# A change to a kernel

A Trainium2 kernel in Tile for eight cores. Each change is traced through the code before it is run; then its result is given, and at the end why.

## The inputs

From the reference program:

~~~python
D_MODEL = 1024
BATCH = 1
SEQ = 256
DEPTH = 2
CHUNK = 64
N_A = DEPTH // 2
N_B = DEPTH - N_A
N_DENSE = (DEPTH + 1) // 2
N_MOE = DEPTH // 2
CONV_WIDTH = 31
HEAD_DIM = 64
N_HEADS = D_MODEL // HEAD_DIM
N_KV_HEADS = 4
GROUP = N_HEADS // N_KV_HEADS
WINDOW_CHUNKS = 2
NUM_BUCKETS = 32
MAX_DISTANCE = 128
D_FF = 2816
N_EXPERTS = 8
TOP_K = 2
D_FF_EXPERT = 3584
EPS = 1e-6
kernel_name = "yoco_conformer_swa_sink_moe"
_drawn_inputs = setup_float32
def setup_float32(seed: int = 0) -> dict:
    key = jax.random.key(0)
    ks = jax.random.split(key, 32)
    f32 = jnp.float32
    def nrm(k, shape, fan_in):
        return jax.random.normal(k, shape, f32) * (fan_in ** -0.5)
    def gain(k, shape):
        return jnp.ones(shape, f32) + 0.01 * jax.random.normal(k, shape, f32)
    def small(k, shape, scale=0.01):
        return scale * jax.random.normal(k, shape, f32)
    D = D_MODEL
    return {
        "x": jax.random.normal(ks[0], (BATCH, SEQ, D), f32),
        "norm_mix_g": gain(ks[1], (DEPTH, D)),
        "norm_ffn_g": gain(ks[2], (DEPTH, D)),
        "conv_pw1_w": nrm(ks[3], (N_A, D, 2 * D), D),
        "conv_pw1_b": small(ks[4], (N_A, 2 * D)),
        "conv_dw_w": nrm(ks[5], (N_A, CONV_WIDTH, D), CONV_WIDTH),
        "conv_dw_b": small(ks[6], (N_A, D)),
        "conv_ln_g": gain(ks[7], (N_A, D)),
        "conv_ln_b": small(ks[8], (N_A, D)),
        "conv_pw2_w": nrm(ks[9], (N_A, D, D), D),
        "conv_pw2_b": small(ks[10], (N_A, D)),
        "kv_norm_g": gain(ks[11], (D,)),
        "w_k": nrm(ks[12], (D, N_KV_HEADS * HEAD_DIM), D),
        "w_v": nrm(ks[13], (D, N_KV_HEADS * HEAD_DIM), D),
        "w_q": nrm(ks[14], (N_B, D, N_HEADS * HEAD_DIM), D),
        "attn_sinks": small(ks[15], (N_B, N_HEADS), 0.5),
        "w_o": nrm(ks[16], (N_B, N_HEADS * HEAD_DIM, D), N_HEADS * HEAD_DIM),
        "rel_bias": small(ks[17], (NUM_BUCKETS, N_HEADS), 0.5),
        "ffd_w_gate": nrm(ks[18], (N_DENSE, D, D_FF), D),
        "ffd_w_up": nrm(ks[19], (N_DENSE, D, D_FF), D),
        "ffd_w_down": nrm(ks[20], (N_DENSE, D_FF, D), D_FF),
        "moe_router_w": nrm(ks[21], (N_MOE, D, N_EXPERTS), D),
        "moe_router_b": small(ks[22], (N_MOE, N_EXPERTS)),
        "moe_w_gate": nrm(ks[23], (N_MOE, N_EXPERTS, D, D_FF_EXPERT), D),
        "moe_w_up": nrm(ks[24], (N_MOE, N_EXPERTS, D, D_FF_EXPERT), D),
        "moe_w_down": nrm(ks[25], (N_MOE, N_EXPERTS, D_FF_EXPERT, D), D_FF_EXPERT),
        "final_norm_g": gain(ks[26], (D,)),
    }
def setup_float32(seed=0):
    import zlib
    import numpy as np
    out = dict(_drawn_inputs(seed))
    spreads = {}
    factors = {'kv_norm_g': 8.0,
     'attn_sinks': 64.0,
     'final_norm_g': 31.468,
     'conv_ln_b': 2.895,
     'moe_router_b': 8.0}
    for name, (base, spread) in spreads.items():
        noise = np.random.default_rng([zlib.crc32(name.encode()), seed]).standard_normal(out[name].shape)
        drawn = base * np.exp(spread * noise) if base else spread * noise
        out[name] = __import__('jax').numpy.asarray(drawn.astype(out[name].dtype))
    for name, factor in factors.items():
        out[name] = (out[name] * factor).astype(out[name].dtype)
    return out
def setup_inputs():
    return {k: jnp.asarray(v).astype(jnp.bfloat16) for k, v in setup_float32(0).items()}
~~~

## The kernel

This version passes the check below. Parts that the changes do not touch are left out, as marked.

~~~python
from contextlib import ExitStack
import concourse.bass as bass
from concourse import mybir
BF = mybir.dt.bfloat16
F32 = mybir.dt.float32
U32 = mybir.dt.uint32
ALU = mybir.AluOpType
AF = mybir.ActivationFunctionType
AX = mybir.AxisListType
E8 = ("core_a", "core_b", "hbm")
E4 = ("core_a", "core_b")
EPS = 1e-6
PREF = 10
DENSE = 3
PRE = 3
GROUPS = [list(range(8))]
BUCKET_RUNS = [
    (15, 0, 37), (14, 37, 64), (13, 64, 82), (12, 82, 96), (11, 96, 105), (10, 105, 112), (9, 112, 116),
    (8, 116, 120), (7, 120, 121), (6, 121, 122), (5, 122, 123), (4, 123, 124), (3, 124, 125), (2, 125, 126),
    (1, 126, 127), (0, 127, 128), (17, 128, 129), (18, 129, 130), (19, 130, 131), (20, 131, 132),
    (21, 132, 133), (22, 133, 134), (23, 134, 135), (24, 135, 139), (25, 139, 143), (26, 143, 150),
    (27, 150, 159), (28, 159, 173), (29, 173, 191),
]
def input_shard_spec():
    return {
        "conv_dw_w": (None, None, E8),
        "conv_dw_b": (None, E8),
# ... lines 28 to 45 left out
def kernel(tc, ins, outs):
    nc = tc.nc
    out = outs[0][0]
    with ExitStack() as st:
        cp = st.enter_context(tc.sbuf_pool(name="const", bufs=1))
        dw = st.enter_context(tc.sbuf_pool(name="dense", bufs=1))
        wp = st.enter_context(tc.sbuf_pool(name="moew", bufs=PREF + DENSE))
        ap = st.enter_context(tc.sbuf_pool(name="acts", bufs=1))
        tp = st.enter_context(tc.sbuf_pool(name="tmp", bufs=2))
        pp = st.enter_context(tc.psum_pool(name="ps", bufs=2))
        dp = st.enter_context(tc.tile_pool(name="dram", bufs=1, space=bass.MemoryType.DRAM))
        ET = mybir.EngineType
        with tc.manual_schedule(engines={ET.PE, ET.DVE, ET.Activation, ET.SP, ET.Pool}):
            body(tc, nc, ins, out, cp, dw, wp, ap, tp, pp, dp)
def body(tc, nc, ins, out, cp, dw, wp, ap, tp, pp, dp):
    V, S, G, T = nc.vector, nc.scalar, nc.gpsimd, nc.tensor
    cur = {}
    def open_next():
        if not cur["stages"]:
            return
        name, make = cur["stages"].pop(0)
        dsts = make()
        cc = tc.collective(replica_groups=GROUPS, shared_outs=[d[:] for d in dsts], sems=len(dsts), stream=name)
        cur.update(cc=cc, h=cc.__enter__(), dsts=dsts, n=0)
    def send(src, pattern, kind="repeat"):
        h, dst, sem = cur["h"], cur["dsts"][cur["n"]], cur["h"].sems[cur["n"]]
        inc = h.remote_dma_broadcast_einops(dst[:], src, remote_sem=sem, **{kind: pattern})
        h.wait_inc(sem, inc, acquire=[dst[:]])
        cur["n"] += 1
        if cur["n"] == len(cur["dsts"]):
            cur["cc"].__exit__(None, None, None)
            open_next()
        return dst
    def by8(t):
        return t[:].rearrange_multi_partition("(q j) f -> q j f", j=8)
    def halves(shape, dt, name, tags=None):
        return lambda: [ap.tile(shape, dt, name=f"{name}{k}", tag=tags[k] if tags else f"{name}{k}") for k in range(2)]
    def rec_tiles():
        return [ap.tile([128, 8, W], BF, name=f"rec{n}", tag=("A21", "rec1", "rec2")[n]) for n, W in enumerate((128, 64, 64))]
    cur["stages"] = [
        ("cs", halves([128, 8, 2], F32, "csA")),
        ("v", halves([128, 8, 128], BF, "vT", ("A20", "A21"))),
        ("x1", halves([128, 8, 128], BF, "x1T", ("A30", "A31"))),
        ("act", halves([128, 8, 384], BF, "actT", ("DG", "A0"))),
        ("x2", halves([128, 8, 128], BF, "x2T", ("A20", "A21"))),
        ("o", halves([128, 8, 128], BF, "oA", ("A30", "A31"))),
        ("xp", halves([128, 8, 81], F32, "xp")),
        ("rec", rec_tiles),
        ("out", lambda: [ap.tile([128, 8, 256], BF, name="oall", tag="A1")]),
    ]
    AG = "R p f -> S p R f"
    CH = "R q j f -> S (R q) j f"
    def psum(tag, dt=F32, n=512):
        return pp.tile([128, n], dt, name=f"ps_{tag}", tag=tag)
    H = range(2)
    sync = nc.sync.dma_start
    pool_dma = nc.gpsimd.dma_start
    x = ins["x"][0]
    X = ap.tile([128, 2, 1024], BF, name="X", tag="A0")
    VA = ap.tile([32, 128], BF, name="VA")
    VB = ap.tile([12, 128], BF, name="VB")
    VC = ap.tile([2, 128], BF, name="VC")
    GN = ap.tile([128, 4, 8], BF, name="GN")
    relb = ap.tile([32, 2], BF, name="relb")
    sync(out=VA[0:31, :], in_=ins["conv_dw_w"][0])
    sync(out=GN[:, 0:2, :], in_=ins["norm_mix_g"].rearrange("l (p j) -> p l j", j=8))
    sync(out=VA[31:32, :], in_=ins["conv_dw_b"][:, :])
    for kt in H:
        sync(out=X[:, kt, :], in_=x[kt * 128:(kt + 1) * 128, :])
    pid = nc.sync.partition_id()
    D = [wp.tile([128, 8, 512], BF, name=f"D{n}", tag="w")[:].rearrange("p a b -> p (a b)") for n in range(DENSE)]
    W1 = D[0][:, 0:2048].rearrange("p (j h n) -> p j h n", j=8, h=2)
    W2 = D[0][:, 2048:3072].rearrange("p (j n) -> p j n", j=8)
    WK, WV = (D[0][:, c:c + 512].rearrange("p (j n) -> p j n", j=8) for c in (3072, 3584))
    WG, WU = (d[:, 0:2816].rearrange("p (j n) -> p j n", j=8) for d in D[1:])
    WQ, WO = (d[:, 2816:3840].rearrange("p (j n) -> p j n", j=8) for d in D[1:])
    w1v = ins["conv_pw1_w"][0].rearrange("(p j) n -> p j n", p=128)
    for h in (1, 0):
        for q in H:
            sync(out=W1[:, 4 * q:4 * q + 4, h, :], in_=w1v[:, 4 * q:4 * q + 4, bass.ds(pid * 128 + h * 1024, 128)])
    sync(out=VC[0:1, :], in_=ins["conv_pw1_b"][0:1, bass.ds(pid * 128, 128)])
    sync(out=VC[1:2, :], in_=ins["conv_pw1_b"][0:1, bass.ds(pid * 128 + 1024, 128)])
    sync(out=VB[11:12, :], in_=ins["norm_ffn_g"][1:2, bass.ds(pid * 128, 128)])
    io8 = ap.tile([128, 8], F32, name="io8")
    G.iota(io8[:], pattern=[[1, 8]], base=0, channel_multiplier=0, allow_small_or_imprecise_dtypes=True)
    pidf = ap.tile([128, 1], F32, name="pidf")
    sync(out=pidf[:], in_=io8[:, bass.ds(pid, 1)])
    WR = dw.tile([128, 8], BF, name="WR")
    rbs = ap.tile([128, 8], BF, name="rbs")
    BR = ap.tile([128, 2, 129], BF, name="BR")
    sinkb = ap.tile([128, 1], BF, name="sinkb")
    gf4 = ap.tile([4, 256], BF, name="gf4")
    def small_loads(n):
        if n == 0:
# ... lines 140 to 143 left out
            pool_dma(out=VB[0:8, :], in_=ins["norm_ffn_g"][1].rearrange("(a b) -> a b", b=128))
        else:
            pool_dma(out=GN[:, 2, :], in_=ins["norm_ffn_g"][0].rearrange("(p j) -> p j", j=8))
            pool_dma(out=GN[:, 3, :], in_=ins["kv_norm_g"][:].rearrange("(p j) -> p j", j=8))
# ... lines 148 to 152 left out
    xo = ap.tile([128, 2, 128], BF, name="xo")
    sync(out=xo[:], in_=x.rearrange("(k p) c -> p k c", p=128)[:, :, bass.ds(pid * 128, 128)])
    for q in range(2):
        sync(out=W2[:, 4 * q:4 * q + 4, :], in_=ins["conv_pw2_w"][0].rearrange("(p j) n -> p j n", p=128)[:, 4 * q:4 * q + 4, :])
    for t, nm_ in ((WG, "ffd_w_gate"), (WU, "ffd_w_up")):
        for q in range(8):
            sync(out=t[:, q, :], in_=ins[nm_][0].rearrange("(p j) n -> p j n", p=128)[:, q, :])
    for q in H:
        sync(out=WQ[:, 4 * q:4 * q + 4, :], in_=ins["w_q"][0].rearrange("(p j) n -> p j n", p=128)[:, 4 * q:4 * q + 4, :])
    for t, nm_ in ((WK, "w_k"), (WV, "w_v")):
        sync(out=t, in_=ins[nm_].rearrange("(p j) n -> p j n", p=128))
    WKV = dw.tile([128, 8, 2, 64], BF, name="WKV")
    WD = dw.tile([128, 3, 8, 128], BF, name="WD")
    V.memset(WD[0:32, 2, :, :], 0.0)
    wdv = ins["ffd_w_down"][0].rearrange("(r q) n -> q r n", q=352)
    for q in range(4):
        for i in H:
            sync(out=WD[:, i, 2 * q:2 * q + 2, :], in_=wdv[i * 128:i * 128 + 128, 2 * q:2 * q + 2, :])
        sync(out=WD[32:128, 2, 2 * q:2 * q + 2, :], in_=wdv[256:352, 2 * q:2 * q + 2, :])
    WF = dw.tile([128, 8, 16], BF, name="WF")
    for q in H:
        sync(out=WO[:, 4 * q:4 * q + 4, :], in_=ins["w_o"][0].rearrange("(p j) n -> p j n", p=128)[:, 4 * q:4 * q + 4, :])
    wg = ins["moe_w_gate"][0, 0]
    wu = ins["moe_w_up"][0, 0]
    wd = ins["moe_w_down"][0, 0]
    wtiles = []
    def load_next():
        n = len(wtiles)
        if n >= 21:
            return
        t = wp.tile([128, 8, 512], BF, name="w", tag="w")
        wtiles.append(t)
        for s in range(8):
            if n < 14:
                f, src = n // 2, (wg, wu)[n % 2]
                for c0, c1 in (((0, 512),) if s % 2 or n >= PREF else ((0, 256), (256, 512))):
                    sync(out=t[:, s, c0:c1], in_=src[s * 128:(s + 1) * 128, f * 512 + c0:f * 512 + c1])
            else:
                i, h = divmod((n - 14) * 8 + s, 2)
                sync(out=t[:, s, :], in_=wd[i * 128:(i + 1) * 128, h * 512:(h + 1) * 512])
    for _ in range(PRE):
        load_next()
    tb = ap.tile([2, 192], BF, name="tb")
    wrm = cp.tile([128, 1], F32, name="wrm")
    V.memset(wrm[:], 0.0)
    S.activation(wrm[:], wrm[:], AF.Tanh)
    dz = cp.tile([128, 512], BF, name="dz")
    V.memset(dz[:], 0.0)
    def warm(n, tag="y"):
        p = psum(tag)
        for _ in range(n):
            T.matmul(p[:], dz[:, 0:128], dz[:], start=True, stop=True)
    ident = cp.tile([128, 128], BF, name="ident")
    G.memset(ident[:], 0.0)
    G.affine_select(out=ident[:], in_=ident[:], compare_op=ALU.not_equal, fill=1.0, base=0, pattern=[[-1, 128]], channel_multiplier=1)
    V.memset(BR[:, 0, 0:64], -1e30)
    ident32 = cp.tile([128, 144], F32, name="ident32")
    V.memset(ident32[:], 0.0)
    onesb = cp.tile([128, 128], BF, name="onesb")
    V.memset(onesb[:], 1.0)
    mhalf = cp.tile([128, 1], F32, name="mhalf")
    V.memset(mhalf[:], -0.5)
    up = ap.tile([128, 286], BF, name="up")
    V.memset(up[:, 0:30], 0.0)
    kv = ap.tile([128, 320], BF, name="kv")
    V.memset(kv[:, 0:64], 0.0)
    V.tensor_copy(ident32[:, 0:128], ident[:])
    acts = [ap.tile([128, 3, 128], BF, name=f"act{kt}") for kt in H]
    io128 = ap.tile([128, 128], F32, name="io128")
    G.iota(io128[:], pattern=[[1, 128]], base=-4096, channel_multiplier=0, allow_small_or_imprecise_dtypes=True)
    ut = ap.tile([128, 128], BF, name="ut")
    G.memset(ut[:], 1.0)
    G.affine_select(out=ut[:], in_=ut[:], compare_op=ALU.is_gt, fill=0.0, base=0, pattern=[[1, 128]], channel_multiplier=-1)
    G.affine_select(out=ut[:], in_=ut[:], compare_op=ALU.not_equal, fill=-4096.0, base=0, pattern=[[1, 128]], channel_multiplier=-1)
    flip = ap.tile([128, 128], BF, name="flip")
# ... lines 228 to 232 left out
    def rstd_of(dst, src):
        V.tensor_scalar(dst, src, 1.0 / 1024, EPS, op0=ALU.mult, op1=ALU.add)
        G.tensor_tensor(dst, dst, mhalf[:, 0:1], ALU.pow)
    def spread(dst, col):
        T.matmul(dst, col.broadcast_to([128, 128]), ident32[:, 0:128], start=True, stop=True)
    def rb_tile(col):
        prb = psum("m")
        spread(prb[:, 0:128], col)
        rb = tp.tile([128, 128], F32, name="rb", tag="rb")
        S.copy(rb[:], prb[:, 0:128])
        return rb
    warm(6)
    psv = psum("m", BF, 1024)
    T.transpose(psv[:, 0:32], VA[:], ident[0:32, 0:32])
    VT = ap.tile([128, 32], F32, name="VT")
    V.tensor_copy(VT[:], psv[:, 0:32])
    g0 = ap.tile([128, 8], F32, name="g0")
    V.tensor_copy(g0[:], GN[:, 0, :])
    VH = ap.tile([128, 31], F32, name="VH")
    V.tensor_scalar_mul(VH[:], VT[:, 0:31], 0.5)
    DG = ap.tile([128, 31, 128], BF, name="DG", tag="DG")
    def dgs(eng, a, b):
        for k in range(a, b):
            if eng is S:
                S.activation(DG[:, k, :], ident[:], AF.Copy, scale=VH[:, k:k + 1])
            else:
                eng.tensor_scalar_mul(DG[:, k, :], ident[:], VH[:, k:k + 1])
    xT = ap.tile([128, 2, 8, 128], BF, name="xT", tag="A1")
    rs0 = []
    dgs(V, 0, 6)
    for kt in H:
        px = psum("y", BF, 1024)
        xv = X[:, kt, :].rearrange("t (p j) -> t j p", j=8)
        for j in range(8):
            T.transpose(px[:, j * 128:(j + 1) * 128], xv[:, j, :], ident[:])
        junk = ap.tile([128, 1024], BF, name="junk", tag="B3")
        ss0 = tp.tile([128, 1], F32, name="ss0", tag="ss0")
# ... lines 270 to 272 left out
        r = tp.tile([128, 1], F32, name="rs0", tag="rs0")
        rstd_of(r[:], ss0[:])
        rs0.append(r)
    warm(3, "g")
    dgs(S, 16, 25)
    dgs(V, 6, 16)
    small_loads(1)
    def pw1_mm():
        ps = []
        for kt in H:
            pg = psum("g")
            pa = psum("u")
            ps.append((pg, pa))
        for h, a in ((1, 0), (0, 1)):
            for kt in H:
                for j in range(8):
                    T.matmul(ps[kt][a][:, 0:128], W1[:, j, h, :], xT[:, kt, j, :], start=(j == 0), stop=(j == 7))
            if h == 1:
                rbs_ = [rb_tile(rs0[kt][:]) for kt in H]
        return ps, rbs_
    ps1, rb0 = pw1_mm()
    dgs(S, 25, 31)
    psw = psum("m", BF, 1024)
    T.transpose(psw[:, 0:2], VC[:], ident[0:2, 0:2])
    VD = ap.tile([128, 2], F32, name="VD")
    V.tensor_copy(VD[:], psw[:, 0:2])
    hb = ap.tile([128, 1], F32, name="hb")
    V.tensor_scalar_mul(hb[:], VD[:, 1:2], 0.5)
    def glu(kt):
        pg, pa = ps1[kt]
        rb = rb0[kt]
        gs = tp.tile([128, 128], F32, name="gs", tag="t0")
        V.tensor_mul(gs[:], pg[:, 0:128], rb[:])
        th = tp.tile([128, 128], F32, name="th", tag="t1")
        S.activation(th[:], gs[:], AF.Tanh, bias=hb[:], scale=0.5)
        a2 = tp.tile([128, 128], F32, name="a2", tag="t2")
        V.tensor_mul(a2[:], pa[:, 0:128], rb[:])
        V.tensor_scalar_add(a2[:], a2[:], VD[:, 0:1])
        V.scalar_tensor_tensor(up[:, 30 + kt * 128:158 + kt * 128], th[:], 1.0, a2[:], op0=ALU.add, op1=ALU.mult)
# ... lines 312 to 315 left out
    def taps(kt, a, b):
        for k in range(a, b):
            T.matmul(pc[kt][:, 0:128], DG[:, k, :], up[:, k + kt * 128:k + kt * 128 + 128], start=(k == 0), stop=(k == 30))
    def conv_out(kt):
        cb = tp.tile([128, 2, 128], BF, name="cb", tag="cb")
        V.tensor_scalar_add(cb[:, 0, :], pc[kt][:, 0:128], VT[:, 31:32])
        S.activation(cb[:, 1, :], pc[kt][:, 0:128], AF.Square, bias=VT[:, 31:32])
        cbs[kt] = cb
    def conv_stat(kt):
        pst = psum("m")
        for a in H:
            T.matmul(pst[:, a:a + 1], cbs[kt][:, a, :], onesb[:, 0:1], start=True, stop=True)
        cs = tp.tile([128, 2], F32, name="cs", tag="cs")
        V.tensor_copy(cs[:], pst[:, 0:2])
        csA[kt] = send(cs[:], AG)
        c3 = tp.tile([128, 128], F32, name="c32", tag="c32")
        S.activation(c3[:], pc[kt][:, 0:128], AF.Identity, bias=VT[:, 31:32])
        c32[kt] = c3
# ... lines 334 to 338 left out
    psw = psum("y", BF, 1024)
    T.transpose(psw[:, 0:12], VB[:], ident[0:12, 0:12])
    T.transpose(psw[0:2, 32:64], relb[:], ident[0:32, 0:32])
    T.transpose(psw[0:2, 64:96], relb[:], flip[0:32, 32:64])
    conv_out(1)
    conv_stat(1)
    VU = ap.tile([128, 12], F32, name="VU")
    V.tensor_copy(VU[:], psw[:, 0:12])
    hln = ap.tile([128, 2], F32, name="hln")
    V.tensor_scalar_mul(hln[:], VU[:, 8:10], 0.5)
    GS = ap.tile([128, 3, 8], F32, name="GS")
    V.tensor_copy(GS[:], GN[:, 1:4, :])
    pxo = psum("y", BF, 1024)
    for kt in H:
        T.transpose(pxo[:, kt * 128:(kt + 1) * 128], xo[:, kt, :], ident[:])
    xr = ap.tile([128, 256], F32, name="xr")
    V.tensor_scalar_add(xr[:], pxo[:, 0:256], VU[:, 10:11])
    relT = ap.tile([2, 64], F32, name="relT")
# ... lines 357 to 360 left out
    def ln_stat(kt):
        lt = tp.tile([128, 2], F32, name="lt", tag="lt")
        V.tensor_reduce(lt[:], csA[kt][:].rearrange("p r f -> p f r"), axis=AX.X, op=ALU.add)
        lr = tp.tile([128, 4], F32, name="lr", tag="lr")
        V.scalar_tensor_tensor(lr[:, 2:3], lt[:, 0:1], 1.0 / 1024 / 1024, lt[:, 0:1], op0=ALU.mult, op1=ALU.mult)
        V.scalar_tensor_tensor(lr[:, 3:4], lt[:, 1:2], 1.0 / 1024, lr[:, 2:3], op0=ALU.mult, op1=ALU.subtract)
        V.tensor_scalar(lr[:, 3:4], lr[:, 3:4], 0.0, EPS, op0=ALU.max, op1=ALU.add)
        G.tensor_tensor(lr[:, 0:1], lr[:, 3:4], mhalf[:], ALU.pow)
        lrs.append((lt, lr))
    def ln_spread(kt):
        lt, lr = lrs[kt]
        plb = psum("m")
        spread(plb[:, 0:128], lr[:, 0:1])
        V.scalar_tensor_tensor(lr[:, 1:2], lt[:, 0:1], -1.0 / 1024, lr[:, 0:1], op0=ALU.mult, op1=ALU.mult)
        spread(plb[:, 128:256], lr[:, 1:2])
        return plb
    def ln_out(kt, plb):
        w = tp.tile([128, 128], F32, name="w", tag="t0")
        V.tensor_mul(w[:], c32[kt][:], plb[:, 0:128])
        V.tensor_add(w[:], w[:], plb[:, 128:256])
        th2 = tp.tile([128, 128], F32, name="th2", tag="t1")
        S.activation(th2[:], w[:], AF.Tanh, bias=hln[:, 1:2], scale=hln[:, 0:1])
        z = tp.tile([128, 128], F32, name="z", tag="t2")
        V.tensor_scalar(z[:], w[:], VU[:, 8:9], VU[:, 9:10], op0=ALU.mult, op1=ALU.add)
        vb = tp.tile([128, 128], BF, name="vb", tag="vb")
        V.scalar_tensor_tensor(vb[:], th2[:], 1.0, z[:], op0=ALU.add, op1=ALU.mult)
        vT.append(send(by8(vb), CH))
# ... lines 388 to 398 left out
    EJ = ap.tile([128, 8, 128], BF, name="EJ", tag="EJ")
    G.memset(EJ[:], 0.0)
    itp = ap.tile([128, 16], F32, name="itp")
    G.iota(itp[:], pattern=[[-1, 16]], base=0, channel_multiplier=1, allow_small_or_imprecise_dtypes=True)
    p16 = ap.tile([128, 1], F32, name="p16")
    G.tensor_scalar_mul(p16[:], pidf[:], 16.0)
    sel = ap.tile([128, 16], BF, name="sel")
    G.tensor_scalar(sel[:], itp[:], p16[:], None, op0=ALU.is_equal)
    gsel = ap.tile([4, 128], BF, name="gsel")
# ... lines 408 to 412 left out
    WR32 = ap.tile([128, 16], F32, name="WR32")
    G.memset(WR32[:], 0.0)
    G.tensor_scalar_mul(WR32[:, 0:8], WR[:], VU[:, 11:12])
    WRh = ap.tile([128, 2, 8], BF, name="WRh")
# ... lines 417 to 423 left out
    for kt in H:
# ... lines 425 to 427 left out
        x1b = tp.tile([128, 128], BF, name="x1b", tag="x1b")
        V.scalar_tensor_tensor(x1b[:], p2[:, 0:128], 0.5, xr[:, kt * 128:(kt + 1) * 128], op0=ALU.mult, op1=ALU.add)
        x1T.append(send(by8(x1b), CH))
        x1_ = ap.tile([128, 128], F32, name=f"x1_{kt}")
# ... lines 432 to 448 left out
    def sq_of(srcT):
        sq = tp.tile([128, 8, 128], BF, name="sq", tag="sqh")
        V.tensor_mul(sq[:, 0:5, :], srcT[:, 0:5, :], srcT[:, 0:5, :])
        S.activation(sq[:, 5:8, :], srcT[:, 5:8, :], AF.Square)
        return sq
    def sumsq(sq):
        pr = psum("m")
        for j in range(8):
            T.matmul(pr[:, 0:1], sq[:, j, :], onesb[:, 0:1], start=(j == 0), stop=(j == 7))
        r2 = tp.tile([128, 1], F32, name="r2", tag="r2")
        rstd_of(r2[:], pr[:, 0:1])
        return r2
    NF = (128, 128, 96)
    rbF, actT = [None] * 2, []
    def ffn_mm(kt, which, p, tiles):
        w = (WG, WU)[which]
        for i in tiles:
            c0 = (0, 128, 224)[i]
            for j in range(8):
                T.matmul(p[:, i * 128:i * 128 + 128], w[:, j, c0:c0 + 128], x1T[kt][:, j, :], start=(j == 0), stop=(j == 7))
    def ffn_gate(kt, pg):
        gs = tp.tile([128, 3, 128], F32, name="gsf", tag="e0")
        th = tp.tile([128, 3, 128], F32, name="thf", tag="e1")
        V.tensor_mul(gs[:], pg[:, 0:384].rearrange("p (a b) -> p a b", a=3), rbF[kt][:].unsqueeze(1).broadcast_to([128, 3, 128]))
        S.activation(th[:], gs[:], AF.Tanh, scale=0.5)
        V.scalar_tensor_tensor(gs[:], th[:], 1.0, gs[:], op0=ALU.add, op1=ALU.mult)
        return gs
    def ffn_act(kt, gs, pu):
        for a_, b_ in ((0, 2), (2, 3)):
            V.tensor_mul(acts[kt][:, a_:b_, :].rearrange("p a b -> p (a b)"), gs[:, a_:b_, :].rearrange("p a b -> p (a b)"), pu[:, a_ * 128:b_ * 128])
    def act_exch(kt):
        actT.append(send(acts[kt][:].rearrange("p a b -> p (a b)"), AG))
    def wq_gain(a, b):
        for j in range(a, b):
            V.tensor_scalar(WQ[:, j, :], WQ[:, j, :], GS[:, 0, j:j + 1], 0.125, op0=ALU.mult, op1=ALU.mult)
    sqs, r2s = [sq_of(x1T[0])], []
    for kt in H:
        pg, pu = psum("g"), psum("u")
        ffn_mm(kt, 0, pg, (0, 1))
        if kt == 0:
            r2s.append(sumsq(sqs[0]))
            wq_gain(0, 3)
            sqs.append(sq_of(x1T[1]))
        ffn_mm(kt, 0, pg, (2,))
        ffn_mm(kt, 1, pu, (0,))
        rbF[kt] = rb_tile(r2s[kt][:])
        ffn_mm(kt, 1, pu, (1, 2))
        gs = ffn_gate(kt, pg)
        if kt == 0:
            r2s.append(sumsq(sqs[1]))
        ffn_act(kt, gs, pu)
        if kt == 0:
            wq_gain(3, 6)
        else:
            wq_gain(6, 8)
        act_exch(kt)
        if kt == 0:
            while len(wtiles) < PREF:
                load_next()
    for j in range(8):
        S.activation(WKV[:, j, 1, :], WV[:, j, :], AF.Copy, scale=GS[:, 2, j:j + 1])
    def router_fold():
        WOT = ap.tile([128, 8, 128], BF, name="WOT", tag="B1")
        for q in H:
            pw = psum("g", BF, 1024)
            for jj in range(4):
                T.transpose(pw[:, jj * 128:(jj + 1) * 128], WO[:, q * 4 + jj, :], ident[:])
            S.copy(WOT[:, q * 4:q * 4 + 4, :].rearrange("p a b -> p (a b)"), pw[:, 0:512])
        pm = psum("u")
        for j in range(8):
            T.matmul(pm[:, j * 8:j * 8 + 8], WOT[:, j, :], WRh[:, 0, :], start=True, stop=False)
            T.matmul(pm[:, j * 8:j * 8 + 8], WOT[:, j, :], WRh[:, 1, :], start=False, stop=True)
        pmv = pm[:, 0:64].rearrange("p (j e) -> p j e", e=8)
        V.tensor_copy(WF[:, :, 0:8], pmv)
        V.tensor_sub(WF[:, :, 8:16], pmv, WF[:, :, 0:8])
    x2, x2T = [], []
    def down(kt):
        pd = psum("y")
        for i, n in enumerate((0, 0, 0)):
            for r in range(8):
                T.matmul(pd[:, 0:128], WD[n:128, i, r, :], actT[kt][n:128, r, i * 128:(i + 1) * 128], start=(i == 0 and r == 0), stop=(i == 2 and r == 7))
        x2_ = ap.tile([128, 128], F32, name=f"x2_{kt}")
        V.scalar_tensor_tensor(x2_[:], pd[:, 0:128], 0.5, rbF[kt][:], op0=ALU.mult, op1=ALU.mult)
        x2b = tp.tile([128, 128], BF, name="x2b", tag="x2b")
        V.tensor_add(x2b[:], x2_[:], x1[kt][:])
        x2T.append(send(by8(x2b), CH))
        V.tensor_add(x2_[:], x2_[:], x1[kt][:])
        x2.append(x2_)
# ... lines 537 to 543 left out
    def qkv_mm(kt):
# ... lines 545 to 552 left out
        for c in H:
            T.matmul(pS[:, c * 129:c * 129 + 129], flip[:], BR[:, 1 if (kt or c) else 0, :], start=(c == 0), stop=False)
        rbA[kt] = rb_tile(r2[:])
        qkv[kt] = (pkv, pq)
        pSs[kt] = pS
    def scores(kt):
# ... lines 559 to 562 left out
        qT = tp.tile([64, 2, 2, 64], BF, name="qT", tag="qT")
# ... lines 564 to 567 left out
        for c in H:
            T.matmul(pS[:, c * 129:c * 129 + 128], qT[:, c, :, :].rearrange("p h q -> p (h q)"),
                     kv[0:64, k0 - 64 + c * 64:k0 + 64 + c * 64], start=False, stop=(c == 1))
        pvb = psum("m", BF, 1024)
        for c in H:
            T.transpose(pvb[:, c * 64:(c + 1) * 64], kv[64:128, k0 - 64 + c * 64:k0 + 64 + c * 64], ident[64:128, 64:128])
        vband = tp.tile([128, 2, 64], BF, name="vband", tag="vband")
        S.copy(vband[:].rearrange("p a b -> p (a b)"), pvb[:, 0:128])
        vbs[kt] = vband
    def softmax(kt):
        pSv = pSs[kt][:, 0:258].rearrange("p (c k) -> p c k", c=2)
        nm = tp.tile([128, 2], F32, name="nm", tag="nm")
        V.tensor_reduce(nm[:], pSv, axis=AX.X, op=ALU.max)
        V.tensor_scalar_mul(nm[:], nm[:], -1.0)
        pr = tp.tile([128, 2, 129], F32, name="pr", tag="pr")
        den = tp.tile([128, 2], F32, name="den", tag="den")
        for c in H:
            S.activation(pr[:, c, :], pSv[:, c, :], AF.Exp, bias=nm[:, c:c + 1], accum_out=den[:, c:c + 1])
        prs[kt], dens[kt] = pr, den
    def softmax2(kt):
        pr, den = prs[kt], dens[kt]
        V.reciprocal(den[:], den[:])
        pn_ = tp.tile([128, 2, 128], BF, name="pn_", tag="pn_")
# ... lines 591 to 593 left out
        for c in H:
            T.transpose(pPT[:, c * 128:(c + 1) * 128], pn_[:, c, :], ident[:])
        PT = tp.tile([128, 2, 128], BF, name="PT", tag="PT")
        V.tensor_copy(PT[:].rearrange("p a b -> p (a b)"), pPT[:, 0:256])
        pO = psum("g")
        for c in H:
            T.matmul(pO[0:64, c * 128:(c + 1) * 128], vbs[kt][:, c, :], PT[:, c, :], start=True, stop=True)
        oT = tp.tile([128, 128], BF, name="oT", tag="oT")
        pOv = pO[0:64, 0:256].rearrange("p (c h q) -> p h c q", c=2, h=2)
        V.tensor_copy(oT[0:64, :].rearrange("p (c q) -> p c q", c=2), pOv[:, 0])
        S.copy(oT[64:128, :].rearrange("p (c q) -> p c q", c=2), pOv[:, 1])
        oA[kt] = send(by8(oT), CH)
    qkv_mm(0)
# ... lines 607 to 616 left out
    def wo(kt):
        p3 = psum("y")
        T.matmul(p3[:, 0:144], x2[kt][:], ident32[:], start=True, stop=False)
        for r in range(8):
            T.matmul(p3[:, 0:128], oA[kt][:, r, :], WO[:, r, :], start=False, stop=False)
            T.matmul(p3[:, 128:144], oA[kt][:, r, :], WF[:, r, :], start=False, stop=(r == 7))
        x3b = tp.tile([128, 81], F32, name="x3b", tag="x3b")
        j3 = tp.tile([128, 128], BF, name="j3", tag="j3")
        S.activation(j3[:], p3[:, 0:128], AF.Square, accum_out=x3b[:, 80:81])
        V.tensor_copy(x3b[:, 0:64].bitcast(BF), p3[:, 0:128])
        V.tensor_copy(x3b[:, 64:80], p3[:, 128:144])
        xp.append(send(x3b[:], AG))
    wo(0)
    wo(1)
    load_next()
    warm(5, "g")
    rbf = ap.tile([128, 8], F32, name="rbf")
    V.tensor_copy(rbf[:], rbs[:])
    sr = ap.tile([128, 2, 17], F32, name="sr")
    rs3 = ap.tile([128, 2, 1], F32, name="rs3")
    lg = ap.tile([128, 2, 8], F32, name="lg")
    mxv = ap.tile([128, 2, 8], F32, name="mxv")
    mxi = ap.tile([128, 2, 8], U32, name="mxi")
    eq = ap.tile([128, 2, 2], F32, name="eq")
    maskb = ap.tile([128, 2], BF, name="maskb")
    Sr = ap.tile([128, 2, 128], BF, name="Sr")
    pps = psum("m")
    pX = [psum("u"), psum("u")]
    pz = psum("y")
    def residual(k):
        for q in range(4):
            T.matmul(pz[:, 0:256], EJ[:, 2 * q + k, :], xp[k][:, 2 * q:2 * q + 2, 0:64].bitcast(BF), start=(k == 0 and q == 0), stop=False)
    def route(kt):
        V.tensor_reduce(sr[:, kt, :], xp[kt][:, :, 64:81].rearrange("p r f -> p f r"), axis=AX.X, op=ALU.add)
        yield
        V.tensor_scalar(rs3[:, kt, :], sr[:, kt, 16:17], 1.0 / 1024, EPS, op0=ALU.mult, op1=ALU.add)
        G.tensor_tensor(rs3[:, kt, :], rs3[:, kt, :], mhalf[:, 0:1], ALU.pow)
        residual(kt)
        yield
# ... lines 656 to 658 left out
        yield
        V.max(mxv[:, kt, :], lg[:, kt, :])
        yield
        V.max_index(mxi[:, kt, :], mxv[:, kt, :], lg[:, kt, :])
# ... lines 663 to 666 left out
        if kt == 0:
            T.matmul(pps[:, 0:1], ut[:], maskb[:, 0:1], start=True, stop=True)
        else:
            T.matmul(pps[:, 1:2], onesb[:], maskb[:, 0:1], start=True, stop=False)
            T.matmul(pps[:, 1:2], ut[:], maskb[:, 1:2], start=False, stop=True)
            for k in H:
                T.matmul(pps[:, 2:3], onesb[:], maskb[:, k:k + 1], start=(k == 0), stop=(k == 1))
        yield
        V.tensor_scalar(Sr[:, kt, :], io128[:], pps[:, kt:kt + 1], rs3[:, kt, :], op0=ALU.is_equal, op1=ALU.mult)
        yield
    ga, gb = route(0), route(1)
    for _ in range(5):
        next(ga)
    for _ in range(4):
        next(gb)
        next(ga)
    for _ in gb:
        pass
    for j in range(8):
        for kt in H:
            T.matmul(pX[j // 4][:, (j % 4) * 128:(j % 4) * 128 + 128], xp[kt][:, j, 0:64].bitcast(BF), Sr[:, kt, :], start=(kt == 0), stop=(kt == 1))
    Xg = ap.tile([128, 8, 128], BF, name="Xg", tag="B2")
    for j in range(8):
        src = pX[j // 4][:, (j % 4) * 128:(j % 4) * 128 + 128]
        if j % 2 == 0:
            V.tensor_scalar_mul(Xg[:, j, :], src, VU[:, j:j + 1])
        else:
            S.activation(Xg[:, j, :], src, AF.Copy, scale=VU[:, j:j + 1])
    slots = ap.tile([128, 3], F32, name="slots")
    cnt = ap.tile([128, 1], mybir.dt.int32, name="cnt")
    extra = ap.tile([128, 2, 1024], BF, name="extra", tag="A1")
    G.memset(extra[:], 0.0)
    gwb = ap.tile([128, 2, 2], BF, name="gwb")
    def prep():
        V.tensor_copy(slots[:], pps[:, 0:3])
        V.tensor_copy(cnt[:], pps[:, 2:3])
        So = ap.tile([128, 2, 128], BF, name="So")
        for kt in range(2):
            V.tensor_scalar(So[:, kt, :], io128[:], pps[:, kt:kt + 1], None, op0=ALU.is_equal)
        df = ap.tile([128, 2, 1], F32, name="df")
        V.tensor_sub(df[:], mxv[:, :, 0:1], mxv[:, :, 1:2])
        tg = ap.tile([128, 2, 1], F32, name="tg")
        S.activation(tg[:], df[:], AF.Tanh, scale=0.5)
        gw = ap.tile([128, 2, 1], F32, name="gw")
        V.tensor_sub(gw[:], eq[:, :, 0:1], eq[:, :, 1:2])
        V.tensor_mul(gw[:], gw[:], tg[:])
        V.tensor_add(gw[:], gw[:], eq[:, :, 0:1])
        V.tensor_add(gw[:], gw[:], eq[:, :, 1:2])
        V.tensor_copy(gwb[:, :, 0:1], gw[:])
        V.tensor_sub(gwb[:, :, 1:2], gw[:], gwb[:, :, 0:1])
        yield
        pgw = psum("m")
        T.matmul(pgw[:, 256:512], gsel[:], gf4[:], start=True, stop=True)
        for kt in range(2):
            T.matmul(pgw[:, 0:2], So[:, kt, :], gwb[:, kt, :], start=(kt == 0), stop=(kt == 1))
        gsl = ap.tile([128, 1], F32, name="gsl")
        V.tensor_reduce(gsl[:], pgw[:, 0:2], axis=AX.X, op=ALU.add)
        V.tensor_scalar_mul(gsl[:], gsl[:], 0.25)
        pST = psum("m", BF, 1024)
        for kt in range(2):
            T.transpose(pST[:, kt * 128:(kt + 1) * 128], So[:, kt, :], ident[:])
        ST = ap.tile([128, 256], BF, name="ST")
        V.tensor_copy(ST[:], pST[:, 0:256])
        GM = ap.tile([128, 32], F32, name="GM")
        V.tensor_reduce(GM[:], ident32[:, 0:128].rearrange("p (q u) -> p u q", q=4), axis=AX.X, op=ALU.add)
        GB = ap.tile([128, 4, 32], F32, name="GB")
        V.tensor_copy(GB[:], GM[:].unsqueeze(1).broadcast_to([128, 4, 32]))
        GF = ap.tile([128, 256], F32, name="GF")
        S.copy(GF[:], pgw[:, 256:512])
        yield ST, gsl, GB, GF
    act = ap.tile([128, 28, 128], BF, name="act", tag="DG")
    for f in range(7):
        gt, utl = wtiles[2 * f], wtiles[2 * f + 1]
        pg, pu = psum("g"), psum("u")
        if f == 0:
            for j in range(8):
                for m in range(4):
                    T.matmul(pg[:, m * 128:(m + 1) * 128], gt[:, j, m * 128:(m + 1) * 128], Xg[:, j, :], start=(j == 0 and m == 0), stop=(j == 7 and m == 3))
        else:
            for m in range(4):
                for j in range(8):
                    T.matmul(pg[:, m * 128:(m + 1) * 128], gt[:, j, m * 128:(m + 1) * 128], Xg[:, j, :], start=(j == 0), stop=(j == 7))
        for m in range(4):
            for j in range(8):
                T.matmul(pu[:, m * 128:(m + 1) * 128], utl[:, j, m * 128:(m + 1) * 128], Xg[:, j, :], start=(j == 0), stop=(j == 7))
        load_next()
        load_next()
        th = tp.tile([128, 512], F32, name="eth", tag="e0")
        S.activation(th[:], pg[:], AF.Tanh, scale=0.5)
        s1 = tp.tile([128, 512], F32, name="es1", tag="e1")
        V.scalar_tensor_tensor(s1[:], th[:], 1.0, pg[:], op0=ALU.add, op1=ALU.mult)
        V.tensor_mul(act[:, f * 4:f * 4 + 4, :].rearrange("p a b -> p (a b)"), s1[:], pu[:])
        if f == 1:
            pre = prep()
            next(pre)
        elif f == 3:
            ST, gsl, GB, GF = next(pre)
    io2 = ap.tile([128, 128], F32, name="io2")
    S2 = ap.tile([128, 2, 2, 128], BF, name="S2")
    Xg2 = ap.tile([128, 8, 128], BF, name="Xg2", tag="A30")
    ST2 = ap.tile([128, 256], BF, name="ST2")
    Y2 = ap.tile([128, 1024], BF, name="Y2", tag="A31")
    th2 = ap.tile([128, 128], F32, name="th2")
    ac2 = ap.tile([128, 128], BF, name="ac2")
    gs2 = ap.tile([128, 1], F32, name="gs2")
    p2 = [psum("u"), psum("u")]
    pq2 = [psum("g"), psum("g")]
    pm2 = psum("m", BF, 1024)
    n_mine = nc.values_load(cnt[0:1, 0:1])
    with tc.If(n_mine > 128):
        V.tensor_scalar_add(io2[:], io128[:], 128.0)
        for kt in H:
# ... lines 779 to 785 left out
        for kt in H:
# ... lines 787 to 789 left out
        for kt in H:
            T.transpose(pm2[:, kt * 128:(kt + 1) * 128], S2[:, 0, kt, :], ident[:])
        V.tensor_copy(ST2[:], pm2[:, 0:256])
        wgv, wuv = (w.rearrange("(s p) c -> p s c", p=128) for w in (wg, wu))
        dn = WD[:, 2, :, :].rearrange("p a b -> p (a b)")
        for c in H:
            T.matmul(p2[c][:], dz[:, 0:128], dz[:], start=True, stop=False)
        with tc.For_i(0, 28, 1) as i:
            for t, src in ((WD[:, 0, :, :], wgv), (WD[:, 1, :, :], wuv)):
                pool_dma(out=t, in_=src[:, :, bass.ds(i * 128, 128)])
            pool_dma(out=dn, in_=wd[bass.ds(i * 128, 128), :])
            for n in H:
                for j in range(8):
                    T.matmul(pq2[n][:, 0:128], WD[:, n, j, :], Xg2[:, j, :], start=(j == 0), stop=(j == 7))
            S.activation(th2[:], pq2[0][:, 0:128], AF.Tanh, scale=0.5)
            V.scalar_tensor_tensor(th2[:], th2[:], 1.0, pq2[0][:, 0:128], op0=ALU.add, op1=ALU.mult)
            V.tensor_mul(ac2[:], th2[:], pq2[1][:, 0:128])
            for c in H:
                T.matmul(p2[c][:], ac2[:], dn[:, c * 512:(c + 1) * 512], start=False, stop=False)
        for c in H:
            T.matmul(p2[c][:], dz[:, 0:128], dz[:], start=False, stop=True)
        for c in H:
            V.tensor_scalar_mul(Y2[:, c * 512:(c + 1) * 512], p2[c][:], gs2[:])
        for kt in H:
            for c in H:
                T.matmul(pq2[c][:], ST2[:, kt * 128:(kt + 1) * 128], Y2[:, c * 512:(c + 1) * 512], start=True, stop=True)
                V.tensor_copy(extra[:, kt, c * 512:(c + 1) * 512], pq2[c][:])
    CW = ((0, 128), (128, 64), (192, 64))
    Y = ap.tile([128, 1024], BF, name="Y", tag="B3")
    pys = [None] * 3
    def dmm(n, a, b):
        c0, W = CW[n]
        if a == 0:
            pys[n] = psum("y" if n == 1 else "u")
        for i in range(a, b):
            rhs = wtiles[14 + i // 4][:, (i % 4) * 2:(i % 4) * 2 + 2, :].rearrange("p a b -> p (a b)").rearrange("p (q c) -> p q c", q=4)[:, :, c0:c0 + W]
            T.matmul(pys[n][:, 0:4 * W], act[:, i, :], rhs, start=(i == 0), stop=(i == 27))
    def scat(n):
        c0, W = CW[n]
        py = pys[n]
        V.tensor_scalar_mul(Y[:, 4 * c0:4 * c0 + 2 * W], py[:, 0:2 * W], gsl[:])
        S.activation(Y[:, 4 * c0 + 2 * W:4 * c0 + 4 * W], py[:, 2 * W:4 * W], AF.Copy, scale=gsl[:])
        part = ap.tile([128, 4, 2, W], BF, name=f"part{n}", tag=("A20", "part1", "part2")[n])
        for kt in H:
            pt = psum("g")
            T.matmul(pt[:, 0:4 * W], ident[:], extra[:, kt, :].rearrange("p (q c) -> p q c", q=4)[:, :, c0:c0 + W], start=True, stop=False)
            T.matmul(pt[:, 0:4 * W], ST[:, kt * 128:(kt + 1) * 128], Y[:, 4 * c0:4 * c0 + 4 * W], start=False, stop=True)
            (V.tensor_copy if kt else S.copy)(part[:, :, kt, :], pt[:, 0:4 * W].rearrange("p (q c) -> p q c", q=4))
        recs.append(send(part[:].rearrange("p q k c -> p (q k) c"), "R (S t) j c -> S (j t) R c", kind="rearrange"))
    def rsum(n):
        c0, W = CW[n]
        for r in range(8):
            T.matmul(pz[:, c0:c0 + W], ident[:], recs[n][:, r, :], start=False, stop=(n == 2 and r == 7))
    recs = []
    dmm(0, 0, 28)
    dmm(1, 0, 6)
    scat(0)
    dmm(1, 6, 28)
    dmm(2, 0, 6)
    scat(1)
    dmm(2, 6, 28)
    scat(2)
    rsum(0)
    rsum(1)
    rsum(2)
    sz = ap.tile([128, 1], F32, name="sz")
    jz = ap.tile([128, 256], F32, name="jz")
    S.activation(jz[:], pz[:, 0:256], AF.Square, accum_out=sz[:])
    pn = psum("m")
    T.matmul(pn[:, 0:1], GB[:].rearrange("p a b -> p (a b)"), sz[:], start=True, stop=True)
    rz = ap.tile([128, 1], F32, name="rz")
    rstd_of(rz[:], pn[:, 0:1])
    ob = ap.tile([128, 256], BF, name="ob")
    V.scalar_tensor_tensor(ob[:], pz[:, 0:256], rz[:], GF[:], op0=ALU.mult, op1=ALU.mult)
    oall = send(ob[:], AG)
    ov = out.rearrange("(k r t) c -> k t r c", k=2, r=8)
    for q in range(4):
        for k in H:
            p0 = 32 * q + 16 * k
            (nc.sync if k else nc.scalar).dma_start(out=ov[k, :, :, q * 256:q * 256 + 256], in_=oall[p0:p0 + 16, :, :])
~~~

## The check

Each version is built for the chip and then run in the instruction-level simulator with its race detector on. The run must end, and the outputs must be finite and agree with the reference within bounds. A version can fail by a data race, a semaphore race, a deadlock, NaN or inf, wrong values, a read of memory that it has not written, or a refusal by the build. The simulator fills memory that was never written with NaN and refuses most reads of bytes that still belong to an earlier tile. Tile gives a tile its slot at its first write; tiles of one tag take their slots in the order in which the code first writes them, while other ready work may be reordered; a deadlock over slots is found when the kernel is built.

## Change 1, to the kernel above

~~~diff
--- before.py
+++ after.py
@@ -81,7 +81,8 @@
     def halves(shape, dt, name, tags=None):
         return lambda: [ap.tile(shape, dt, name=f"{name}{k}", tag=tags[k] if tags else f"{name}{k}") for k in range(2)]
     def rec_tiles():
-        return [ap.tile([128, 8, W], BF, name=f"rec{n}", tag=("A21", "rec1", "rec2")[n]) for n, W in enumerate((128, 64, 64))]
+        R = ap.tile([128, 8, 256], BF, name="rec", tag="A1")
+        return [R[0:64, :, :], R[64:96, :, :], R[96:128, :, :]]
     cur["stages"] = [
         ("cs", halves([128, 8, 2], F32, "csA")),
         ("v", halves([128, 8, 128], BF, "vT", ("A20", "A21"))),
@@ -91,7 +92,7 @@
         ("o", halves([128, 8, 128], BF, "oA", ("A30", "A31"))),
         ("xp", halves([128, 8, 81], F32, "xp")),
         ("rec", rec_tiles),
-        ("out", lambda: [ap.tile([128, 8, 256], BF, name="oall", tag="A1")]),
+        ("out", lambda: [ap.tile([128, 8, 256], BF, name="oall", tag="oall")]),
     ]
     AG = "R p f -> S p R f"
     CH = "R q j f -> S (R q) j f"
@@ -188,8 +189,13 @@
                 for c0, c1 in (((0, 512),) if s % 2 or n >= PREF else ((0, 256), (256, 512))):
                     sync(out=t[:, s, c0:c1], in_=src[s * 128:(s + 1) * 128, f * 512 + c0:f * 512 + c1])
             else:
-                i, h = divmod((n - 14) * 8 + s, 2)
-                sync(out=t[:, s, :], in_=wd[i * 128:(i + 1) * 128, h * 512:(h + 1) * 512])
+                k = (n - 14) * 8 + s
+                if k < 28:
+                    sync(out=t[:, s, :], in_=wd[k * 128:(k + 1) * 128, 0:512])
+                else:
+                    h, i = divmod(k - 28, 14)
+                    sync(out=t[:, s, :].rearrange("p (a c) -> p a c", a=2),
+                         in_=wd[i * 256:(i + 1) * 256, 512 + h * 256:768 + h * 256].rearrange("(a p) c -> p a c", p=128))
     for _ in range(PRE):
         load_next()
     tb = ap.tile([2, 192], BF, name="tb")
@@ -202,6 +208,7 @@
         p = psum(tag)
         for _ in range(n):
             T.matmul(p[:], dz[:, 0:128], dz[:], start=True, stop=True)
+        return p
     ident = cp.tile([128, 128], BF, name="ident")
     G.memset(ident[:], 0.0)
     G.affine_select(out=ident[:], in_=ident[:], compare_op=ALU.not_equal, fill=1.0, base=0, pattern=[[-1, 128]], channel_multiplier=1)
@@ -629,7 +636,7 @@
     wo(0)
     wo(1)
     load_next()
-    warm(5, "g")
+    PG = [warm(3, "g"), warm(2, "g")]
     rbf = ap.tile([128, 8], F32, name="rbf")
     V.tensor_copy(rbf[:], rbs[:])
     sr = ap.tile([128, 2, 17], F32, name="sr")
@@ -643,6 +650,8 @@
     pps = psum("m")
     pX = [psum("u"), psum("u")]
     pz = psum("y")
+    ncl = ap.tile([128, 1], mybir.dt.int32, name="ncl")
+    cnt = ap.tile([128, 1], mybir.dt.int32, name="cnt")
     def residual(k):
         for q in range(4):
             T.matmul(pz[:, 0:256], EJ[:, 2 * q + k, :], xp[k][:, 2 * q:2 * q + 2, 0:64].bitcast(BF), start=(k == 0 and q == 0), stop=False)
@@ -682,9 +691,14 @@
         next(ga)
     for _ in gb:
         pass
+    V.tensor_scalar(ncl[:], pps[:, 2:3], 1.0, 128.0, op0=ALU.max, op1=ALU.min)
+    V.tensor_copy(cnt[:], pps[:, 2:3])
     for j in range(8):
         for kt in H:
             T.matmul(pX[j // 4][:, (j % 4) * 128:(j % 4) * 128 + 128], xp[kt][:, j, 0:64].bitcast(BF), Sr[:, kt, :], start=(kt == 0), stop=(kt == 1))
+    n_occ = nc.tensor.value_load(ncl[0:1, 0:1], min_val=1, max_val=128)
+    occ = nc.tensor.shape_register(4)
+    nc.tensor.move_shape([occ], [[(1, n_occ)]])
     Xg = ap.tile([128, 8, 128], BF, name="Xg", tag="B2")
     for j in range(8):
         src = pX[j // 4][:, (j % 4) * 128:(j % 4) * 128 + 128]
@@ -693,13 +707,11 @@
         else:
             S.activation(Xg[:, j, :], src, AF.Copy, scale=VU[:, j:j + 1])
     slots = ap.tile([128, 3], F32, name="slots")
-    cnt = ap.tile([128, 1], mybir.dt.int32, name="cnt")
-    extra = ap.tile([128, 2, 1024], BF, name="extra", tag="A1")
+    extra = ap.tile([128, 2, 1024], BF, name="extra", tag="A0")
     G.memset(extra[:], 0.0)
     gwb = ap.tile([128, 2, 2], BF, name="gwb")
     def prep():
         V.tensor_copy(slots[:], pps[:, 0:3])
-        V.tensor_copy(cnt[:], pps[:, 2:3])
         So = ap.tile([128, 2, 128], BF, name="So")
         for kt in range(2):
             V.tensor_scalar(So[:, kt, :], io128[:], pps[:, kt:kt + 1], None, op0=ALU.is_equal)
@@ -737,18 +749,20 @@
     act = ap.tile([128, 28, 128], BF, name="act", tag="DG")
     for f in range(7):
         gt, utl = wtiles[2 * f], wtiles[2 * f + 1]
-        pg, pu = psum("g"), psum("u")
+        pg, pu = PG[f % 2], pX[f % 2]
+        def part_of(p, t, m, j, **kw):
+            T.matmul(p[:, m * 128:(m + 1) * 128].shape_from_register(occ), t[:, j, m * 128:(m + 1) * 128], Xg[:, j, :].shape_from_register(occ), **kw)
         if f == 0:
             for j in range(8):
                 for m in range(4):
-                    T.matmul(pg[:, m * 128:(m + 1) * 128], gt[:, j, m * 128:(m + 1) * 128], Xg[:, j, :], start=(j == 0 and m == 0), stop=(j == 7 and m == 3))
+                    part_of(pg, gt, m, j, start=(j == 0 and m == 0), stop=(j == 7 and m == 3))
         else:
             for m in range(4):
                 for j in range(8):
-                    T.matmul(pg[:, m * 128:(m + 1) * 128], gt[:, j, m * 128:(m + 1) * 128], Xg[:, j, :], start=(j == 0), stop=(j == 7))
+                    part_of(pg, gt, m, j, start=(j == 0), stop=(j == 7))
         for m in range(4):
             for j in range(8):
-                T.matmul(pu[:, m * 128:(m + 1) * 128], utl[:, j, m * 128:(m + 1) * 128], Xg[:, j, :], start=(j == 0), stop=(j == 7))
+                part_of(pu, utl, m, j, start=(j == 0), stop=(j == 7))
         load_next()
         load_next()
         th = tp.tile([128, 512], F32, name="eth", tag="e0")
@@ -814,42 +828,44 @@
             for c in H:
                 T.matmul(pq2[c][:], ST2[:, kt * 128:(kt + 1) * 128], Y2[:, c * 512:(c + 1) * 512], start=True, stop=True)
                 V.tensor_copy(extra[:, kt, c * 512:(c + 1) * 512], pq2[c][:])
-    CW = ((0, 128), (128, 64), (192, 64))
+    CQ = ((0, 2), (2, 1), (3, 1))
     Y = ap.tile([128, 1024], BF, name="Y", tag="B3")
     pys = [None] * 3
     def dmm(n, a, b):
-        c0, W = CW[n]
         if a == 0:
             pys[n] = psum("y" if n == 1 else "u")
         for i in range(a, b):
-            rhs = wtiles[14 + i // 4][:, (i % 4) * 2:(i % 4) * 2 + 2, :].rearrange("p a b -> p (a b)").rearrange("p (q c) -> p q c", q=4)[:, :, c0:c0 + W]
-            T.matmul(pys[n][:, 0:4 * W], act[:, i, :], rhs, start=(i == 0), stop=(i == 27))
+            k, h = (i, 0) if n == 0 else (28 + (n - 1) * 14 + i // 2, i % 2)
+            W = 512 if n == 0 else 256
+            T.matmul(pys[n][:, 0:W], act[:, i, :], wtiles[14 + k // 8][:, k % 8, h * 256:h * 256 + W], start=(i == 0), stop=(i == 27))
     def scat(n):
-        c0, W = CW[n]
+        q0, nq = CQ[n]
+        c0, W = q0 * 256, nq * 256
         py = pys[n]
-        V.tensor_scalar_mul(Y[:, 4 * c0:4 * c0 + 2 * W], py[:, 0:2 * W], gsl[:])
-        S.activation(Y[:, 4 * c0 + 2 * W:4 * c0 + 4 * W], py[:, 2 * W:4 * W], AF.Copy, scale=gsl[:])
-        part = ap.tile([128, 4, 2, W], BF, name=f"part{n}", tag=("A20", "part1", "part2")[n])
+        V.tensor_scalar_mul(Y[:, c0:c0 + W // 2], py[:, 0:W // 2], gsl[:])
+        S.activation(Y[:, c0 + W // 2:c0 + W], py[:, W // 2:W], AF.Copy, scale=gsl[:])
+        part = ap.tile([128, nq, 2, 256], BF, name=f"part{n}", tag=("A20", "part1", "part2")[n])
         for kt in H:
             pt = psum("g")
-            T.matmul(pt[:, 0:4 * W], ident[:], extra[:, kt, :].rearrange("p (q c) -> p q c", q=4)[:, :, c0:c0 + W], start=True, stop=False)
-            T.matmul(pt[:, 0:4 * W], ST[:, kt * 128:(kt + 1) * 128], Y[:, 4 * c0:4 * c0 + 4 * W], start=False, stop=True)
-            (V.tensor_copy if kt else S.copy)(part[:, :, kt, :], pt[:, 0:4 * W].rearrange("p (q c) -> p q c", q=4))
+            T.matmul(pt[:, 0:W], ident[:], extra[:, kt, c0:c0 + W], start=True, stop=False)
+            T.matmul(pt[:, 0:W], ST[:, kt * 128:(kt + 1) * 128], Y[:, c0:c0 + W], start=False, stop=True)
+            (V.tensor_copy if kt else S.copy)(part[:, :, kt, :], pt[:, 0:W].rearrange("p (q c) -> p q c", q=nq))
         recs.append(send(part[:].rearrange("p q k c -> p (q k) c"), "R (S t) j c -> S (j t) R c", kind="rearrange"))
     def rsum(n):
-        c0, W = CW[n]
+        q0, nq = CQ[n]
+        p0, p1 = 32 * q0, 32 * (q0 + nq)
         for r in range(8):
-            T.matmul(pz[:, c0:c0 + W], ident[:], recs[n][:, r, :], start=False, stop=(n == 2 and r == 7))
+            T.matmul(pz[:, 0:256], ident[p0:p1, :], recs[n][:, r, :], start=False, stop=(n == 2 and r == 7))
     recs = []
     dmm(0, 0, 28)
-    dmm(1, 0, 6)
+    dmm(1, 0, 8)
     scat(0)
-    dmm(1, 6, 28)
-    dmm(2, 0, 6)
+    dmm(1, 8, 28)
+    dmm(2, 0, 8)
     scat(1)
-    dmm(2, 6, 28)
+    dmm(2, 8, 28)
+    rsum(0)
     scat(2)
-    rsum(0)
     rsum(1)
     rsum(2)
     sz = ap.tile([128, 1], F32, name="sz")
~~~

### Trace

1. Hunks in order.
- `rec_tiles`: one tile R [128,8,256] BF in tag A1, cut at partitions 0:64, 64:96 and 96:128. Tags rec1 and rec2 go, and A21 loses a tenant.
- `oall`: its own tag, 4096 bytes.
- `load_next`: new layout for w14..w20.
- `warm` returns its tile, and PG keeps two "g" banks.
- `ncl` and `cnt` are written before the gather. A PE register `n_occ` and a shape register `occ` are added.
- `extra` moves to tag A0.
- The f loop reuses PG and pX, with `occ` columns per matmul.
- `dmm`, `scat` and `rsum` are recut by 256-column quarters, and `rsum(0)` moves ahead of `scat(2)`.

2. Space and tags. rec1 and rec2 were 8·64·2 = 1024 bytes each, and oall adds 4096, so growth is about 2 KiB plus the small `ncl`. Some allocations are left out, so a full total cannot be formed. A1 now holds xT (4096 bytes), then R (4096). The printed reads of xT are the pw1 matmuls, long before the rec stage opens at the last `xp` send. A0 holds X (4096), actT1 (8·384·2 = 6144), then extra (4096). `down(1)` is printed before `G.memset(extra[:], 0.0)`, so the tenants come in order.

3. Weight layout. For n=14, s=0, k=0: rows 0:128, columns 0:512. For n=17, s=3, k=27: rows 3456:3584. At k=28, h=0 and i=0: rows 0:256, columns 512:768, with row block a in half a. At k=41, i=13: rows 3328:3584. At k=42, h=1: columns 768:1024. At k=55 the last rows are 3328:3584.
`dmm(0)` reads k=i, 512 wide. `dmm(1)` reads k=28+i//2, half i%2, which is rows i·128. At i=27, k=41 and half 1: rows 3456:3584. `dmm(2)` ends at k=55, in w20 slice 7. Every read matches its load.

4. Are w19 and w20 loaded? Thirteen tiles exist before f=0. The loop adds w13/w14, w15/w16, ..., w19/w20 at f=3. With 13 slots, w20 takes w7's slot, and w7 was read at f=3. Closed.

5. Do unwritten columns hold NaN or stale data? With n_occ=60, each m block of pg receives columns 0:60. `PG = [warm(3, "g"), warm(2, "g")]` writes all 512 columns of both banks with products of the zero `dz`. pX received all 512 columns from the gather. For slots at or above the count, `Sr` matches no token (io128 starts at -4096, and selected tokens carry rank-4096), so those columns are 0. The result is (tanh 0 + 1)·0·0 = 0 in `act`, for every f. A `start` clears bits, not data, so the zeros stay. Count 0 becomes 1 and counts above 128 become 128.

6. Order in the reused banks. The pu matmuls of f=0 overwrite pX[0] after `Xg` was read from it. They also read Xg, and Tile tracks the reuse of the same tile. At f=2, PG[0] is rewritten after the `S.activation` and `scalar_tensor_tensor` reads of f=0, again on a named tile. Does another "g" or "u" tile demand a slot while these live? `prep` takes "m" only; pq2 and p2 first write after f=6. Part of `route` is left out; its printed part takes none.

7. `n_occ`. V writes `ncl` from pps column 2, the count on every partition, and the PE load follows. `cnt` is written earlier than before and still ahead of `values_load`. The shape-register calls are new; no printed line shows them illegal.

8. `scat` and the exchange. Y, py and extra now use natural columns: 0:512, 512:768, 768:1024. For n=0, part is [128,2,2,256], 2048 bytes in A20. The pattern gives j·t = 4·16 = 64 partitions; n=1 and n=2 give 32. The destinations are 64, 32 and 32 partitions, and partition 32q+16k+t agrees with the output's `p0 = 32 * q + 16 * k`. Each slice has its own semaphore in `send`.

9. `rsum` values. `ident[p0:p1, :]` against recs at the same partitions adds into rows p0:p1 and adds 0 elsewhere. Starts 0, 64 and 96 are legal row positions. `rsum(0)` ahead of `scat(2)` waits only for the first exchange, which no core makes depend on it, so there is no cycle.

10. Is the PE order within pz sufficient? All old rsum matmuls had K=128, the whole array. Now `rsum(0)` uses rows 0:64, `rsum(1)` rows 64:96 and `rsum(2)` rows 96:128, all writing `pz[:, 0:256]`, the same bank and all four quadrants. Between `rsum(0)` and `rsum(1)` stand the K=128 matmuls of `scat(2)`, which occupy every row group.
Between `rsum(1)` and `rsum(2)` stands nothing: r=7 on rows 64:96 is followed by r=0 on rows 96:128. The Trainium skill's TensorE page says matmuls in distinct row groups run concurrently, starts about 4 ns apart. Its PSUM page says different row tiles may not access one bank at the same time, that software must order them, and that two such writes of one tiling mode in one bank × quadrant raise a collision or give wrong sums.

11. Does something else order that pair? `rsum(2)` waits for recs[2], whose senders need their own `scat(2)`, but `scat(2)` precedes `rsum(1)` in the PE queue here. That arrival therefore does not prove `rsum(1)` finished. Tile gives two TensorE instructions queue order only, which does not cover different row tiles of one tiling mode. The page also says matmuls start and complete in program order, so a final value may still be right; that does not keep the two writes out of the bank together. In practice recs[2] probably lands after `rsum(1)` drains, so overlap is possible rather than certain.

12. Weighing. Layout, exchange, stale columns and slots all close. What remains is the unordered pair of PE writes to pz from row tiles 64 and 96, a PSUM bank conflict. It would be met near the end, if the detector holds row tiles apart. The forecast is a race there, with a pass as the close alternative; the new shape-register operands are a smaller doubt.

Verdict before the run: it fails with a data race (chance of passing: 46 in 100).

### Result

The version failed with a data race.

~~~text
concourse.bass_interp.WorkerRaceCondition: Worker process crashed during simulation: 1 (exit code 1), 2 (exit code 1), 3 (exit code 1), 4 (exit code 1), 5 (exit code 1), 6 (exit code 1), 7 (exit code 1), 8 (exit code 1)
Worker 1 raised bass_rust.PsumBankConflict: PSUM bank conflict (core 0): PE WRITE(ps_y_1374) and the earlier PE WRITE(ps_y_1374) both use PSUM bank 1, partitions 0-31, and nothing orders them: the earlier instruction is PE instruction #2122 and engine PE is only synchronized with PE instructions through #2106. PSUM collision: two Tensor Engine matmuls from different row tiles (stationary operands at SBUF partitions 64 and 96, tiling mode 32x128) write the same PSUM bank quadrant (partitions 0-127 and 0-127) without ordering. The PE array runs different row tiles of one tiling mode concurrently [cut]
Prior Instruction I-2295 :  PE Matmult out=[dt.float32@ps_y_1374_set:[[512, 128], [1, 256]]] in=[dt.bfloat16@rec_1341_set+132864:[[2048, 32], [1, 256]], dt.bfloat16@ident_235_set+8192:[[128, 32], [1, 128]]] start_tensor_calc=False stop_tensor_calc=False tile_size=(32, 128) tile_position=(64, 0) ldweights=False  layer=timed_kernel
Current Instruction I-2296 :  PE Matmult wait:S[DMAHOSTGEN0_88]>=112 out=[dt.float32@ps_y_1374_set:[[512, 128], [1, 256]]] in=[dt.bfloat16@rec_1341_set+196608:[[2048, 32], [1, 256]], dt.bfloat16@ident_235_set+12288:[[128, 32], [1, 128]]] start_tensor_calc=False stop_tensor_calc=False tile_size=(32, 128) tile_position=(96, 0) ldweights=False  layer=timed_kernel
Prior Instruction Traceback:
File "kernel.py", line 59, in kernel
body(tc, nc, ins, out, cp, dw, wp, ap, tp, pp, dp)
File "kernel.py", line 869, in body
rsum(1)
File "kernel.py", line 858, in rsum
T.matmul(pz[:, 0:256], ident[p0:p1, :], recs[n][:, r, :], start=
~~~

## Trying a fix

Steps 10 and 11 found this fault: the message names `rsum(1)` at SBUF partition 64 and the current matmul at 96, both writing `ps_y_1374`, the tile `pz`, with the earlier #2122 beyond the synchronized #2106. Reading R over 64:128 at once removes the pair, while `rsum(0)` stays early.

~~~diff
--- before.py
+++ after.py
@@ -83,4 +83,5 @@
     def rec_tiles():
         R = ap.tile([128, 8, 256], BF, name="rec", tag="A1")
+        cur["R"] = R
         return [R[0:64, :, :], R[64:96, :, :], R[96:128, :, :]]
     cur["stages"] = [
@@ -852,9 +853,7 @@
             (V.tensor_copy if kt else S.copy)(part[:, :, kt, :], pt[:, 0:W].rearrange("p (q c) -> p q c", q=nq))
         recs.append(send(part[:].rearrange("p q k c -> p (q k) c"), "R (S t) j c -> S (j t) R c", kind="rearrange"))
-    def rsum(n):
-        q0, nq = CQ[n]
-        p0, p1 = 32 * q0, 32 * (q0 + nq)
+    def rsum(p0, p1):
         for r in range(8):
-            T.matmul(pz[:, 0:256], ident[p0:p1, :], recs[n][:, r, :], start=False, stop=(n == 2 and r == 7))
+            T.matmul(pz[:, 0:256], ident[p0:p1, :], cur["R"][p0:p1, r, :], start=False, stop=(p1 == 128 and r == 7))
     recs = []
     dmm(0, 0, 28)
@@ -865,8 +864,7 @@
     scat(1)
     dmm(2, 8, 28)
-    rsum(0)
+    rsum(0, 64)
     scat(2)
-    rsum(1)
-    rsum(2)
+    rsum(64, 128)
     sz = ap.tile([128, 1], F32, name="sz")
     jz = ap.tile([128, 256], F32, name="jz")
~~~

The last eight matmuls share row tile 64, so queue order suffices among them. They wait for both late exchanges; the third includes this core's own send, made after `scat(2)` and therefore after `rsum(0, 64)`. That orders row tiles 0 and 64. Space and sums are unchanged. The risks are how the detector carries that order, how a read spanning two acquired slices waits, and the shape-register operands, whose values were not yet compared. Chance of passing: 83 in 100.

The patched version passed the check.

The run confirms that one 64-row sum over R's rows 64:128, beside `rsum(0, 64)`, passes, though not on a chip. It is a cure: the two late slices share a row tile, and the third exchange orders the rest. It gives up summing the second slice before the third arrives; `rsum(0, 64)` keeps its early place. The run does not test the `scat(2)` ordering alone.

## Why change 1 failed

The deciding rule is the Trainium skill's on PSUM: matmuls from different row tiles of one tiling mode may not write one bank × quadrant at the same time, and software must order them. Before the change `ident[:]` gave every `rsum` matmul into `pz` all 128 rows.

The skill page reports error 1004 for such writes at four or more fp32 columns; here there are 256. A chip would be harmed whenever they overlap (not run).

The trace in hindsight. The forecast was right, and by the real cause: steps 10 and 11 hold on the deciding pair. The recounted numbers hold too: 2048 bytes of growth in step 2, the rows in step 3, thirteen tiles in step 4, 64, 32 and 32 partitions in step 8. One sentence is wrong in step 2: no call of `down(1)` is printed, only `def down(kt)`. The order it claims still holds, because `wo(1)` reads `x2[1]`, which among the printed lines only `down` appends, and `wo(1)` is printed before `G.memset(extra[:], 0.0)`.

Step 11's "recs[2] probably lands after `rsum(1)` drains" was a guess on timing; the missing order is a fault whatever the timing. Step 7 left the shape-register operands open: the patched version keeps them and passes, values included. Steps 5 and 6 leaned partly on left-out routing lines, which the patched version also keeps.

To carry over. When a matmul's contraction is cut to part of the partitions, work out each one's row tile and tiling mode, and check that matmuls of one tiling mode from different row tiles do not write the same PSUM bank × quadrant with only queue order between them.
